# A change to a kernel

A Trainium2 kernel in Tile. Each change is traced through the code before it is run; then its result is given, and at the end why.

## The inputs

From the reference program:

~~~python
D_MODEL = 1024
BATCH = 1
SEQ = 256
DEPTH = 2
N_A = DEPTH // 2
N_B = DEPTH - N_A
CONV_WIDTH = 31
N_HEADS = 8
HEAD_DIM = 64
V_DIM = 2 * HEAD_DIM
QK_WIDTH = 2 * N_HEADS * HEAD_DIM
V_WIDTH = N_HEADS * V_DIM
N_BUCKETS = 32
MAX_DISTANCE = 128
Q_BLOCK = 128
N_EXPERTS = 16
N_GROUPS = 4
EXPERTS_PER_GROUP = N_EXPERTS // N_GROUPS
TOP_K = 2
D_EXPERT = 512
ALPHA = (2.0 * DEPTH) ** 0.25
BETA = (8.0 * DEPTH) ** -0.25
LN_EPS = 1e-5
DEPTH_2 = 1
N_META = 16
SSD_HEAD_DIM = 64
SSD_INNER = D_MODEL
SSD_HEADS = SSD_INNER // SSD_HEAD_DIM
SSD_GROUPS = 2
SSD_STATE = 128
SSD_CONV = 4
CHUNK = 128
SB_HEAD_DIM = 64
SB_WIDTH = D_MODEL
SB_HEADS = SB_WIDTH // SB_HEAD_DIM
MIX_WIDTH = SSD_INNER + SB_WIDTH
D_FF = 256 * ((8 * D_MODEL // 3 + 255) // 256)
FFN_CONV = 3
EPS = 1e-6
XBC_WIDTH = SSD_INNER + 2 * SSD_GROUPS * SSD_STATE
OFF_Z = 0
OFF_XBC = OFF_Z + SSD_INNER
OFF_DT = OFF_XBC + XBC_WIDTH
OFF_Q = OFF_DT + SSD_HEADS
OFF_K = OFF_Q + SB_WIDTH
OFF_V = OFF_K + SB_WIDTH
def setup_inputs(seed=0):
    out = dict(first_inputs(seed))
    for name, value in second_inputs(seed + 1).items():
        if name != "x":
            out[name + "_2"] = value
    return out
def setup_inputs(seed=0):
    import zlib
    import numpy as np
    out = dict(_drawn_inputs(seed))
    spreads = {}
    factors = {'b_subln_g': 2.852, 'ssd_conv_b_2': 6.832, 'ffn_conv_b_2': 8.0}
    for name, (base, spread) in spreads.items():
        noise = np.random.default_rng([zlib.crc32(name.encode()), seed]).standard_normal(out[name].shape)
        drawn = base * np.exp(spread * noise) if base else spread * noise
        out[name] = __import__('jax').numpy.asarray(drawn.astype(out[name].dtype))
    for name, factor in factors.items():
        out[name] = (out[name] * factor).astype(out[name].dtype)
    return out
~~~

## The kernel

This version passes the check below. Parts that the changes do not touch are left out, as marked.

~~~python
import math
from contextlib import ExitStack
import ml_dtypes
import numpy as np
import concourse.bass as bass
import concourse.tile as tile
from concourse import mybir
F32 = mybir.dt.float32
FR = mybir.dt.float32r
BF16 = mybir.dt.bfloat16
I32 = mybir.dt.int32
AF = mybir.ActivationFunctionType
ALU = mybir.AluOpType
AX = mybir.AxisListType
P = 128
D = 1024
KT = D // P
T = 256
TB = T // P
DEPTH = 2
CW = 31
NH = 8
N_BUCKETS = 32
MAX_DISTANCE = 128
NE = 16
NG = 4
EG = 4
DE = 512
CAP = 64
ALPHA = (2.0 * DEPTH) ** 0.25
LN_EPS = 1e-5
LAMBDA_INIT = 0.8 - 0.6 * math.exp(-0.3 * 1)
NMETA = 16
L = NMETA + T
SH = 16
EPS = 1e-6
DFF = 2816
FT = DFF // P
XT = 12
NEG = -1e30
RING2 = 16
RING3 = (4, 8)
RING4 = 8
W = dict(start=20, a=16, l0=16, lg=9, pos=(5, 8), f0=22, f1=22, l1=18, mix=20)
CONV_PE = (5, 6, 7)
TAPS = 4
# ... lines 47 to 53 stand in the diff
COLS = {
    "a": [("b_pw1", 16), ("w_dw", KT * CW), ("b_dw", KT), ("a_g", KT), ("a_b", KT)],
    "m": [("subln_g", 1), ("mix_g0", KT), ("mix_b0", KT), ("ffn_g0", KT), ("ffn_b0", KT), ("mix_g1", KT), ("mix_b1", KT),
          ("router_w", KT * NE)],
    "e": [("fin_g", KT), ("fin_b", KT), ("mix_pre", KT), ("cw", XT * 4), ("cb", XT), ("ssd_g", KT), ("sb_g", KT), ("mix_post", KT),
          ("ffn_pre", KT), ("fw", FT * 3), ("fb", FT), ("ssd_d", KT), ("w_dt", KT * 16)],
}
COL_AT = {}
for _g, _c in COLS.items():
    _n = 0
    for _name, _w in _c:
        COL_AT[_name] = (_g, _n)
        _n += _w
ROWS = [("b_pw2", D), ("mix_g0", D), ("mix_b0", D), ("ffn_g0", D), ("ffn_b0", D), ("mix_g1", D), ("mix_b1", D),
        ("ffn_post", D), ("router_b", NE), ("dt_bias", 16), ("a_log", 16), ("lam", 256)]
ROW_AT = {}
_n = 0
for _name, _w in ROWS:
    ROW_AT[_name] = (_n, _w)
    _n += _w
NROW = _n
def shape_constants():
    i = np.arange(P)
    tie = np.where(np.arange(4)[None, :] < np.arange(4)[:, None], 0.0, np.finfo(np.float32).tiny)
    last = np.ones((P, 3))
    last[:112, 2] = 0.0
    return {
        "m": {"ident": np.eye(P), "iota": np.broadcast_to(1 + np.arange(CAP), (P, CAP)), "tie": np.broadcast_to(tie.reshape(1, 16), (P, 16))},
        "mb": {"before": i[:, None] < i[None, :], "ones_b": np.ones((P, P))},
        "e": {"tri": i[:, None] <= i[None, :], "mean": np.full((P, P), 1.0 / D), "ntri": -(i[:, None] >= i[None, :]).astype(np.float32),
              "ones": np.ones((P, P)), "nones": -np.ones((P, P)), "last": last},
        "eb": {"ident_b": np.eye(P), "mgt": np.where(i[:, None] > i[None, :], NEG, 0.0), "mge": np.where(i[:, None] >= i[None, :], NEG, 0.0),
               "mge_last": np.where((i[:, None] >= i[None, 112:]) | (i[:, None] < 112), NEG, 0.0)},
    }
def bucket_onehot():
    m = np.arange(384)
    rel = 255 - m
    n = np.maximum(rel, 0)
    nf = np.maximum(n, 1).astype(np.float32)
    me = N_BUCKETS // 2
    large = me + (np.log(nf / np.float32(me)) / np.float32(math.log(MAX_DISTANCE / me)) * np.float32(N_BUCKETS - me)).astype(np.int32)
    large = np.minimum(large, N_BUCKETS - 1)
    b = np.where(n < me, n, large)
    oh = (b[None, :] == np.arange(N_BUCKETS)[:, None]) & (rel >= 0)[None, :]
    neg = np.where(rel >= 0, 0.0, NEG)[None, :]
    out = np.zeros((N_BUCKETS + 1, 384), np.float32)
    out[:N_BUCKETS] = oh
    out[N_BUCKETS:] = neg
    return out
CST, CST_AT = {}, {}
for _g, _c in shape_constants().items():
    _n = 0
    for _name, _v in _c.items():
        CST_AT[_name] = (_g, _n, _v.shape[1])
        _n += _v.shape[1]
    CST[_g] = np.concatenate([np.asarray(_v, np.float32) for _v in _c.values()], 1).astype(ml_dtypes.bfloat16 if _g.endswith("b") else np.float32)
def feat(v):
    v = np.asarray(v)
    return v.reshape(-1, P).T
def pack(I):
    g = {k: np.asarray(v) for k, v in I.items()}
    a = {}
    x = g["x"][0]
    a["x"] = x
    a["xT"] = x.T.reshape(KT, P, T).transpose(1, 0, 2)
    c = {}
    c["b_pw1"] = feat(g["a_b_pw1"][0])
    c["w_dw"] = g["a_w_dw"][0].T.reshape(KT, P, CW).transpose(1, 0, 2).reshape(P, -1)
    c["b_dw"] = feat(g["a_b_dw"][0])
    c["a_g"] = feat(g["a_ln_g"][0])
    c["a_b"] = feat(g["a_ln_b"][0])
    c["subln_g"] = g["b_subln_g"][0].reshape(P, 1)
    c["fin_g"] = feat(g["ln_ffn_g"][1])
    c["fin_b"] = feat(g["ln_ffn_b"][1])
    c["mix_pre"] = feat(g["mix_pre_g_2"][0])
    c["cw"] = g["ssd_conv_w_2"][0].T.reshape(XT, P, 4).transpose(1, 0, 2).reshape(P, -1)
    c["cb"] = feat(g["ssd_conv_b_2"][0])
    c["ssd_g"] = feat(g["ssd_norm_g_2"][0])
    c["sb_g"] = feat(g["sb_norm_g_2"][0])
# ... lines 133 to 142 left out
    c["router_w"] = g["router_w"].reshape(KT, P, NE).transpose(1, 0, 2).reshape(P, -1)
# ... lines 144 to 171 left out
    for l in range(DEPTH):
        us = []
        for p in range(NE // 2):
# ... lines 175 to 195 left out
class Net:
    LAG = LAGS[0]
    def __init__(self, tc, I, out, dbg=None):
        self.tc = tc
        self.nc = tc.nc
        self.I = I
# ... lines 202 to 205 left out
        self.live = []
# ... lines 207 to 211 left out
        self.held = {}
# ... lines 213 to 218 left out
        self.held[name] = pool.tile(list(src.shape), BF16 if name[-1] == "b" else F32, name=name)
        dma(self.held[name], src)
    def col(self, name, j=0, n=1):
        g, at = COL_AT[name]
        return self.held[f"cols_{g}"][:, at + j:at + j + n]
    def cst(self, name):
        g, at, n = CST_AT[name]
        return self.held[f"cst_{g}"][:, at:at + n]
    def row(self, name, pool, tag, late=False):
        at, n = ROW_AT[name]
# ... lines 229 to 235 left out
        return self.ps.tile([P, 512], F32, tag="ps", name=name)
    def pool(self, ctx, name, bufs, side="right", **k):
        return ctx.enter_context(self.tc.tile_pool(name=name, bufs=bufs, side=side, reuse_waits="tile", **k))
# ... lines 239 to 270 left out
    def open_ring(self, ctx, ring, n):
        self.flush()
# ... lines 273 to 276 left out
    def flush(self, lag=0):
        while len(self.used) > lag:
            r = self.used.pop(0)
            if r in self.rings and self.issued < len(self.plan) and self.retire.get(r, self.plan[self.issued][0]) == self.plan[self.issued][0]:
                self.issue(r)
    def half(self, nm, i, s):
        if not self.live:
            self.flush()
# ... lines 285 to 287 left out
        self.flush(self.LAG)
# ... lines 289 to 291 left out
    def after(self, ins, prev):
        self.tc.add_manual_dep(ins.ins, prev.ins.name, mybir.DependencyInfo(mybir.DependencyClass.NoSync, mybir.DependencyReason.DATA), reason="order")
        return ins
    def preload(self, table):
        a = self.nc.scalar
        i = a.preload_act_table_set(table) if isinstance(table, str) else a.preload_act_table(table)
        self.tc.keep_in_program_order(i)
    def warm(self, n):
        pw = self.bank("warm")
        for _ in range(n):
            m = self.nc.tensor.matmul(pw, self.warm_b, self.warm_b[:, 0:1].to_broadcast([P, 512]), start=True, stop=True)
# ... lines 303 to 317 left out
        mm(ps, lh, rh, start=first, stop=False)
        mm(ps, lh, rl, start=False, stop=False)
        mm(ps, ll, rh, start=False, stop=last)
    def rsqrt(self, v, shape, name):
# ... lines 322 to 324 left out
        yi = y.bitcast(I32)
        nc.vector.tensor_scalar(yi, v.bitcast(I32), 1, None, op0=ALU.arith_shift_right)
# ... lines 327 to 332 left out
    def rsqrt_wide(self, pm, y, n, name):
# ... lines 334 to 336 left out
        if name == "mix":
            nc.scalar.activation(y, pm, AF.Ln, bias=self.eps)
        nc.vector.tensor_scalar(v, pm, EPS, None, op0=ALU.add)
        if name != "mix":
# ... lines 341 to 355 left out
    def normalize(self, src, dst, name, table=None):
# ... lines 357 to 366 left out
        if table:
            self.preload(table)
# ... lines 369 to 388 left out
    def build(self, phases="ABCDE"):
        tc, nc = self.tc, self.nc
        self.order(phases)
        with ExitStack() as ctx:
# ... lines 393 to 399 left out
            self.preload(AF.Sigmoid)
            self.warm(W["start"])
# ... lines 402 to 422 left out
            self.flush()
            c3.close()
            self.warm(W["f0"])
            self.normalize(src, xs, "f0")
# ... lines 427 to 434 left out
            self.flush()
# ... lines 436 to 440 left out
            if "E" in phases:
                self.warm(W["f1"])
                self.normalize(src, xs, "f1")
# ... lines 444 to 446 left out
    def inject(self, name):
        xs = [self.act.tile([P, D], F32, tag=f"xacc{tb}", name=f"inj_{name}{tb}") for tb in range(TB)]
# ... lines 449 to 466 left out
    def rel_bias(self, pool):
# ... lines 468 to 477 left out
        nc.scalar.dma_start(self.vecd, vec.unsqueeze(1).to_broadcast([NH, P, 384]))
# ... lines 479 to 486 left out
    def phase_a(self, late, early, c3):
# ... lines 488 to 513 left out
        def diags():
            n = 0
            for i in range(NPE):
                for k in range(0, CW, TAPS):
                    t = e4.tile([P, 2, TAPS, P], FR, tag="dg", name=f"dg{i}_{k}")
                    at, m = i * CW + k, min(TAPS, CW - k)
                    for s, w in enumerate((wch.bitcast(F32), wcl)):
# ... lines 521 to 525 left out
                        else:
                            nc.gpsimd.tensor_tensor(t[:, s, :m], self.ident.unsqueeze(1).to_broadcast([P, m, P]),
                                                    w[:, at:at + m].unsqueeze(2).to_broadcast([P, m, P]), ALU.mult)
# ... lines 529 to 540 left out
        res = [self.act.tile([P, D], F32, tag=f"xacc{tb}", name=f"res{tb}") for tb in range(TB)]
# ... lines 542 to 574 left out
        self.preload("natural_log_exp_and_others")
# ... lines 576 to 581 left out
                nc.tensor.transpose(halves[tb][j // 4][:, j % 4 * P:(j % 4 + 1) * P], y[:, j, tb * P:(tb + 1) * P], self.ident)
        self.warm(W["a"])
        self.normalize(halves, n, "a", AF.Silu)
        early.close()
        self.open_ring(c3, "ring3", RING3[0])
        self.open_ring(c3, "ring5", RING3[1])
        sh = a.tile([P, KT, T], FR, tag="ah", name="sh")
        sl = a.tile([P, KT, T], FR, tag="al", name="sl")
        def evac(j, pt):
            s = a2.tile([P, T], F32, tag="sil", name=f"sil{j}")
            nc.scalar.activation(s, pt, AF.Silu, bias=self.col("a_b", j), scale=self.col("a_g", j))
            nc.vector.tensor_copy(sh[:, j], s)
            nc.vector.tensor_tensor(sl[:, j], s, sh[:, j].bitcast(F32), ALU.subtract)
        self.to_fm(n, evac, "s")
        for tb in range(TB):
            self.tc.keep_in_program_order(nc.vector.scalar_tensor_tensor(res[tb], res[tb], ALPHA, bp2, op0=ALU.mult, op1=ALU.add))
        self.preload("natural_log_exp_and_others")
        self.proj_q("pw2", range(4), sh, sl, lo=nc.gpsimd, done= lambda tb, nh, pp: nc.vector.tensor_tensor(
            res[tb][:, nh * 512:(nh + 1) * 512], pp, res[tb][:, nh * 512:(nh + 1) * 512], ALU.add))
        self.rows[0] = self.mix_rows(0)
        self.warm(W["l0"])
        self.norm_rows(res, "l0", AF.Sigmoid)
        late.close()
        self.open_ring(c3, "ring4", RING4)
        return res
    def proj_q(self, nm, units, ah, al, done, pp=None, lo=None):
        pp = pp or [[self.bank(f"{nm}_{tb}{nh}") for nh in range(2)] for tb in range(TB)]
        k0 = 0
        for u in units:
            w = self.unit(nm, u)
            hl = {}
            steps = [(kk, tb, nh) for kk in range(2) for tb in range(TB) for nh in range(2)]
            if u == KT // 2 - 1:
                steps.sort(key=lambda x: x[1:])
            for kk, tb, nh in steps:
                if kk not in hl:
                    hl[kk] = self.split_half(w, kk, lo=lo if not k0 else None)
                    k0 += 1
                wh, wl = hl[kk]
                k = 2 * u + kk
                s = slice(nh * 512, nh * 512 + 512)
                t = slice(tb * P, tb * P + P)
                self.mm3(pp[tb][nh], ah[:, k, t], al[:, k, t], wh[:, s], wl[:, s], k == 0, k == KT - 1)
                if k == KT - 1:
                    done(tb, nh, pp[tb][nh])
        return pp
    def mix_rows(self, l, late=True):
        return [self.row(f"mix_{c}{l}", self.yy, t, late) for c, t in (("g", "yh"), ("b", "yl"))]
    def moe(self, l, n, gname, bname, last_rings, rows):
        nc = self.nc
        with ExitStack() as ctx:
            b1 = self.pool(ctx, f"mb1_{l}", 1)
            b2 = self.pool(ctx, f"mb2_{l}", 2)
            self.LAG = LAGS[1]
            self.retire = {r: f"moe{l}" for r in last_rings}
            xacc = n
            x1 = [self.act.tile([P, D], F32, tag=f"x{tb}", name=f"x1_{l}{tb}") for tb in range(TB)]
            g_row, b_row = rows
            half = b1.tile([P, KT // 2, T], F32, tag="xe", name=f"x1T{l}")
            x1T = [half[:, 0:2], half[:, 2:4]] + [b1.tile([P, 2, T], F32, tag=t, name=f"x1T{l}{t}") for t in ("S", "sT")]
            def evac(j, pt):
                d = x1T[j // 2][:, j % 2]
                if j // 2 % 2 == 0:
                    nc.vector.tensor_scalar(d, pt, self.col(gname, j), self.col(bname, j), op0=ALU.mult, op1=ALU.add)
                else:
                    nc.scalar.activation(d, pt, AF.Identity, bias=self.col(bname, j), scale=self.col(gname, j))
            self.to_fm(n, evac, f"x1T{l}")
            lg = self.bank(f"lg{l}")
            affT = b1.tile([NE, T], F32, tag="h", name=f"affT{l}")
            rw = self.col("router_w", 0, KT * NE).rearrange("p (k e) -> p k e", k=KT)
            for k in range(KT):
                nc.tensor.matmul(lg[:NE, :T], rw[:, k], x1T[k // 2][:, k % 2], start=k == 0, stop=k == KT - 1)
            nc.scalar.activation(affT, lg[:NE, :T], AF.Sigmoid)
            pa = self.bank(f"aff{l}")
            for tb in range(TB):
                nc.tensor.transpose(pa[:, tb * NE:(tb + 1) * NE], affT[:, tb * P:(tb + 1) * P], self.ident[:NE, :NE])
            aff = pa[:, :TB * NE].rearrange("p (t e) -> p t e", t=TB)
            self.warm(W["lg"])
            for tb, eng in enumerate((nc.vector, nc.gpsimd)):
# ... lines 661 to 668 stand in the diff
                st = sts[:, p % 2]
                for tb in range(TB):
                    nc.vector.tensor_tensor(st[:, tb], self.cst("iota").unsqueeze(1).to_broadcast([P, 2, CAP]),
                                            posm[:, tb, 2 * p:2 * p + 2].unsqueeze(2).to_broadcast([P, 2, CAP]), ALU.is_equal)
                return st
            def gather(p, st):
                xe = b1.tile([P, KT, P], F32, tag="xe", name=f"xe{l}{p}")
                for h in range(2):
                    px = self.bank(f"px{l}{p}{h}").rearrange("p (k s) -> p k s", k=4)
                    for k in range(4):
                        c = slice((4 * h + k) * P, (4 * h + k + 1) * P)
                        for tb in range(TB):
                            nc.tensor.matmul(px[:, k], x1[tb][:, c], st[:, tb].rearrange("p e s -> p (e s)"), start=tb == 0, stop=tb == TB - 1)
                    if h:
                        nc.scalar.activation(xe[:, 4 * h:4 * h + 4], px, AF.Copy)
                    else:
                        nc.vector.tensor_copy(xe[:, 4 * h:4 * h + 4], px)
                return xe
            def slots(p, st):
                pt = self.bank(f"pst{l}{p}")
                sT = sTs[:, p % 2]
                gc = b2.tile([P, 1], F32, tag="gc", name=f"gc{l}{p}")
                for tb in range(TB):
                    nc.tensor.transpose(pt[:, tb * P:(tb + 1) * P], st[:, tb].rearrange("p e s -> p (e s)"), self.ident)
                for e in range(2):
                    for tb in range(TB):
                        nc.tensor.matmul(pt[64 * e:64 * e + 64, TB * P:TB * P + 1], st[:, tb, e], gates[:, tb, 2 * p + e:2 * p + e + 1], start=tb == 0, stop=tb == TB - 1)
                nc.vector.tensor_copy(sT, pt[:, :TB * P].rearrange("p (t s) -> p t s", t=TB))
                nc.vector.tensor_copy(gc, pt[:, TB * P:TB * P + 1])
                return sT, gc
            def col2(ps, a, b, ra, rb, first, last):
                nc.tensor.matmul(ps[0:64], a, ra, start=first, stop=last)
                self.upped = nc.tensor.matmul(ps[64:128], b, rb, start=first, stop=last)
            def two_halves(i, s, k):
                return [self.half(f"moe{l}", i + e, s).rearrange("p (k n) -> p k n", k=k) for e in range(2)]
            def up(p, q, xe, name):
                ps = self.bank(f"{name}{l}{p}")
                for h in range(2):
                    for s in range(2):
                        wa, wb = two_halves(12 * p + 4 * q + 2 * h, s, 2)
                        for kk in range(2):
                            k = 4 * h + 2 * s + kk
                            col2(ps, xe[:, k, 0:64], xe[:, k, 64:128], wa[:, kk], wb[:, kk], k == 0, k == KT - 1)
                return ps
            def combine(yh, yl, sT, p, last=None, tbs=range(TB)):
                pin = (lambda ins: self.after(ins, self.upped)) if last and p < 7 else lambda ins: None
                for tb in tbs:
                    for nh in range(2):
                        pc = last[tb][nh] if last else self.bank(f"pc{l}{p}{tb}{nh}")
                        s = slice(nh * 512, nh * 512 + 512)
                        pin(nc.tensor.matmul(pc, sT[:, tb], yh[:, s], start=not last, stop=False))
                        pin(nc.tensor.matmul(pc, sT[:, tb], yl[:, s], start=False, stop=not last or p == 7))
# ... lines 721 to 728 stand in the diff
            def split(tb, high, low, eng):
                xh, xl = [self.act.tile([P, D], FR, tag=t, name=f"x{c}_{l}{tb}") for c, t in (("h", high), ("l", low))]
                nc.scalar.activation(xh, xacc[tb], AF.Copy)
                eng.tensor_tensor(xl, xacc[tb], xh.bitcast(F32), ALU.subtract)
                return xh, xl
            def residual(tb, xh, xl):
                for nh in range(2):
                    s = slice(nh * 512, (nh + 1) * 512)
                    nc.tensor.matmul(sums[tb][nh], identr, xh[:, s], start=True, stop=False)
                    nc.tensor.matmul(sums[tb][nh], identr, xl[:, s], start=False, stop=False)
            for p in range(8):
                if p == 7:
                    parts = split(0, "x0", "x1", nc.gpsimd)
                pg = up(p, 0, xe, "pg")
                if p == 7:
                    sums = [[self.bank(f"sum{l}{tb}{nh}") for nh in range(2)] for tb in range(TB)]
                    residual(0, *parts)
                    parts = split(1, "xacc0", "x0", nc.vector)
                pu = up(p, 1, xe, "pu")
                if p == 7:
                    residual(1, *parts)
                h = b1.tile([P, DE], F32, tag="h", name=f"h{l}{p}")
                nc.scalar.activation(h, pg, AF.Silu)
                if p == 7:
                    self.preload("natural_log_exp_and_others")
                nc.vector.tensor_tensor(h, h, pu, ALU.mult)
# ... lines 755 to 766 stand in the diff
                    combine(*prev, sums, [0])
                pt = self.bank(f"pht{l}{p}").rearrange("p (k s) -> p k s", k=4)
                for k in range(4):
                    nc.tensor.transpose(pt[:, k], h[:, k * P:(k + 1) * P], self.ident)
                hT = b1.tile([P, 4, P], F32, tag="h", name=f"hT{l}{p}")
                nc.scalar.activation(hT[:, 0:2], pt[:, 0:2], AF.Copy)
                nc.vector.tensor_copy(hT[:, 2:4], pt[:, 2:4])
                if prev:
                    combine(*prev, sums, [1] if sums else range(TB))
                py = [self.bank(f"py{l}{p}{nh}") for nh in range(2)]
                for hh in range(2):
                    for kk in range(2):
                        wa, wb = two_halves(12 * p + 8 + 2 * hh, kk, 1)
                        k = 2 * hh + kk
                        for nh in range(2):
                            s = slice(nh * 512, nh * 512 + 512)
                            col2(py[nh], hT[:, k, 0:64], hT[:, k, 64:128], wa[:, 0, s], wb[:, 0, s], k == 0, k == 3)
                yh = self.yy.tile([P, D], FR, tag="yh", name=f"yh{l}{p}")
                yl = self.yy.tile([P, D], FR, tag="yl", name=f"yl{l}{p}")
                for nh in range(2):
                    s = slice(nh * 512, nh * 512 + 512)
                    nc.scalar.activation(yh[:, s], py[nh], AF.Copy, scale=gc)
                    nc.vector.scalar_tensor_tensor(yl[:, s], py[nh], gc, yh[:, s].bitcast(F32), op0=ALU.mult, op1=ALU.subtract)
                prev = (yh, yl, sT, p)
            combine(*prev, sums)
            if f"y{2 * l + 1}0" in self.dbg:
                for tb in range(TB):
                    t = self.act.tile([P, D], F32, tag=f"xacc{tb}", name=f"d_{l}{tb}")
                    for nh in range(2):
                        nc.vector.tensor_copy(t[:, nh * 512:(nh + 1) * 512], sums[tb][nh])
                    self.dump(f"y{2 * l + 1}{tb}", t)
        self.LAG = LAGS[0]
        return [self.act.tile([P, D], F32, tag=f"xacc{tb}", name=f"y_{l}{tb}") for tb in range(TB)], sums
    def rank(self, pool, v, n, name):
        nc = self.nc
        g = v.shape[1]
        vi = v.unsqueeze(2).to_broadcast([P, g, n, n])
        vj = v.unsqueeze(3).to_broadcast([P, g, n, n])
        tie = self.cst("tie").rearrange("p (j i) -> p j i", j=4)[:, :n, :n].unsqueeze(1).to_broadcast([P, g, n, n])
        d = pool.tile([P, g, n, n], F32, tag="h", name=f"rkd_{name}")
        nc.vector.tensor_tensor(d, vi, vj, ALU.subtract)
        nc.vector.tensor_tensor(d, d, tie, ALU.is_ge)
        rk = pool.tile([P, g, n], F32, tag=f"rk{g}", name=f"rk_{name}")
        nc.vector.tensor_reduce(rk, d, AX.X, ALU.add)
        return rk
    def route(self, l, b1, aff):
        nc = self.nc
        t1 = lambda name, shape, dt=F32, tag=None: b1.tile(shape, dt, tag=tag or name, name=f"{name}{l}")
        sel = t1("sel", [P, TB * NG, EG])
        nc.vector.tensor_tensor(sel.rearrange("p (t g) e -> p t (g e)", t=TB), aff, self.rbias.unsqueeze(1).to_broadcast([P, TB, NE]), ALU.add)
        rk = self.rank(b1, sel, EG, f"e{l}")
        top = t1("top", [P, TB * NG, EG])
        nc.vector.scalar_tensor_tensor(sel, rk, 1.5, sel, op0=ALU.is_lt, op1=ALU.mult)
        gs = t1("gs", [P, TB, NG])
        nc.vector.tensor_reduce(gs.rearrange("p t g -> p (t g)"), sel, AX.X, ALU.add)
        nc.vector.tensor_scalar(top, rk, 1.5, None, op0=ALU.is_lt)
        rg = self.rank(b1, gs, NG, f"g{l}")
        mask = t1("mask", [P, TB, NE], tag="sel")
        maskb = t1("maskb", [P, TB, NE], BF16)
        for m in (maskb, mask):
            nc.vector.scalar_tensor_tensor(m.rearrange("p t (g e) -> p (t g) e", g=NG), rg.rearrange("p t g -> p (t g)").unsqueeze(2).to_broadcast([P, TB * NG, EG]),
                                           0.5, top, op0=ALU.is_lt, op1=ALU.mult)
        pp = self.bank(f"pos{l}")
        nc.tensor.matmul(pp[:, 0:16], self.cst("before"), maskb[:, 0], start=True, stop=True)
        nc.tensor.matmul(pp[:, 16:32], self.cst("ones_b"), maskb[:, 0], start=True, stop=False)
# ... lines 832 to 856 stand in the diff
            w = self.yy.tile([P, D], F32, tag="yl", name="ovw")[:, :512]
            nc.sync.dma_start(w, units[bass.ds(p * 12 + i, 1), :, kk * 512:(kk + 1) * 512].rearrange("o p n -> p (o n)"))
# ... lines 859 to 864 stand in the diff
                    pt = self.bank("ovt").rearrange("p (k s) -> p k s", k=4)
                    for k in range(4):
                        nc.tensor.transpose(pt[:, k], x1[tb][:, (4 * h + k) * P:(4 * h + k + 1) * P], self.ident)
                    nc.vector.tensor_copy(xT[:, 4 * h:4 * h + 4], pt)
                with tc.For_i(0, NE // 2) as p:
                    for s in range(2):
                        pq = []
                        for q in range(2):
                            ps = self.bank(f"ov{q}")
                            for k in range(KT):
                                nc.tensor.matmul(ps, xT[:, k], chunk(p, 4 * q + 2 * (k // 4) + s, k % 4), start=k == 0, stop=k == KT - 1)
                            pq.append(ps)
                        hh = self.yy.tile([P, 2, DE], F32, tag="yh", name="ovh")
                        h, hT = hh[:, 0], hh[:, 1].rearrange("p (k s) -> p k s", k=4)
                        nc.scalar.activation(h, pq[0], AF.Silu)
                        nc.vector.tensor_tensor(h, h, pq[1], ALU.mult)
                        pt = self.bank("ovt").rearrange("p (k s) -> p k s", k=4)
                        for k in range(4):
                            nc.tensor.transpose(pt[:, k], h[:, k * P:(k + 1) * P], self.ident)
                        nc.vector.tensor_copy(hT, pt)
                        for nh in range(2):
                            ps = self.bank("ovy")
                            for k in range(4):
# ... lines 888 to 894 stand in the diff
        nc = self.nc
        late, early = ExitStack(), ExitStack()
        a = self.pool(late, "pcl", 1)
        self.wsp = self.pool(late, "wspc", 3)
        e1 = self.pool(early, "pce", 1)
        if self.vecd is None:
            self.rel_bias(e1)
        e2 = self.pool(early, "pce2", 2)
        e4 = self.pool(early, "pce4", 4)
        g_row = self.row("ffn_g0", self.yy, "yh")
        b_row = self.row("ffn_b0", self.yy, "yl")
        top = ExitStack()
        ex = self.pool(top, "pcx", 1)
        xh = ex.tile([P, KT, T], FR, name="cxh")
        xl = ex.tile([P, KT, T], FR, name="cxl")
        def evac(j, pt):
            t = e4.tile([P, 384], F32, tag="e", name=f"xt{j}")[:, :T]
            self.moved = nc.scalar.activation(t, pt, AF.Identity, bias=self.col("ffn_b0", j), scale=self.col("ffn_g0", j))
            nc.vector.tensor_copy(xh[:, j], t)
            (nc.gpsimd if j in (1, 3, 5) else nc.vector).tensor_tensor(xl[:, j], t, xh[:, j].bitcast(F32), ALU.subtract)
        w0 = self.unit("wk", 0)
        ahead = [self.split_half(w0, 0, nc.gpsimd, self.rooted), self.split_half(w0, 1, nc.vector, self.scaled)]
        self.to_fm(n, evac, "x2T")
        first = [(nc.vector, self.moved)]
        lp = self.row("lam", e1, "lam").rearrange("p (a b d) -> p a b d", a=2, b=2)
        lpp = e1.tile([P, 2, 64], F32, name="lpp")
        le = self.tiny.tile([P, 2], F32, tag="le", name="le")
        nlam = e1.tile([P, 1], F32, name="nlam")
        gl = e1.tile([P, 1], F32, name="gl")
        xacc = n
        def dense(nm, u, done):
            w = None if ahead else self.unit(nm, u)
            if nm == "wk":
                pb = self.bank(f"{nm}{u}").rearrange("p (s t) -> p s t", s=2)
            for s in range(2):
                if nm == "wq":
                    pb = {s: self.bank(f"{nm}{u}{s}")[:, :T]}
                wh, wl = [t.rearrange("p (k m) -> p k m", k=KT) for t in (ahead.pop(0) if ahead else self.split_half(w, s, *first.pop() if first else ()))]
                for k in range(KT):
                    self.mm3(pb[:, s] if nm == "wk" else pb[s], wh[:, k], wl[:, k], xh[:, k], xl[:, k], k == 0, k == KT - 1)
                if nm == "wq":
                    done(s, pb[s])
            if nm == "wk":
                done(slice(0, 2), pb)
        V = [e1.tile([P, D], F32, name=f"V{tb}") for tb in range(TB)]
        def values(nh):
            pp = [self.bank(f"wv{nh}{tb}") for tb in range(TB)]
            for u in range(2):
                w = self.unit("wv", 2 * nh + u)
                for s in range(2):
                    wh, wl = [t.rearrange("p (k m) -> p k m", k=2) for t in self.split_half(w, s)]
                    for kk in range(2):
                        k = 4 * u + 2 * s + kk
                        for tb in range(TB):
                            t = slice(tb * P, tb * P + P)
                            self.mm3(pp[tb], xh[:, k, t], xl[:, k, t], wh[:, kk], wl[:, kk], k == 0, k == KT - 1)
            for tb in range(TB):
                nc.scalar.activation(V[tb][:, nh * 512:(nh + 1) * 512], pp[tb], AF.Copy)
        def project(u):
            kq = []
            for nm in ("wk", "wq"):
                t = e2.tile([P, 2, T], F32, tag=nm, name=f"{nm}T{u}")
                dense(nm, u, lambda s, pb: nc.scalar.activation(t[:, s], pb, AF.Copy))
                kq.append(t)
            return kq
        def bias(u):
            bt = e2.tile([P, 2, 256], F32, tag="bt", name=f"bt{u}")
            nc.scalar.dma_start(bt, bass.AP(tensor=self.vecd.tensor, offset=self.vecd.offset + 2 * u * P * 384 + P - 1, ap=[[383, P], [P * 384, 2], [1, 256]]))
            return bt
        def scores(u, kt, qt):
            bt = bias(u)
            pbs = {}
            for b in range(2):
                for hh in range(2):
                    pbs[hh, b] = self.bank(f"sc{u}{hh}{b}")
                for q in range(2):
                    for hh in range(2):
                        r = slice(64 * hh, 64 * hh + 64)
                        pb = pbs[hh, b]
# ... lines 974 to 980 left out
            for b in range(2):
                for hh in range(2):
# ... lines 983 to 987 left out
                    nc.vector.tensor_reduce(m[:, 0:1], e[:, :256], AX.X, ALU.max, negate=True)
                    nc.vector.tensor_reduce(m[:, 1:2], e[:, 256:], AX.X, ALU.max, negate=True)
# ... lines 990 to 1012 left out
        def attend(u, pTs):
# ... lines 1014 to 1027 left out
            nc.vector.tensor_tensor(o.rearrange("p q h d -> p (q h) d"), po.rearrange("p q h d -> p (q h) d"),
                                    r.unsqueeze(2).to_broadcast([P, 4, P]), ALU.mult)
# ... lines 1030 to 1040 left out
        nc.vector.tensor_reduce(le, lpp, AX.X, ALU.add)
# ... lines 1042 to 1047 left out
        for tb in range(TB):
            self.tc.keep_in_program_order(nc.vector.scalar_tensor_tensor(xacc[tb], n[tb], ALPHA, g_row, op0=ALU.mult, op1=ALU.mult))
            nc.vector.scalar_tensor_tensor(xacc[tb], b_row, ALPHA, xacc[tb], op0=ALU.mult, op1=ALU.add)
# ... lines 1051 to 1058 left out
        t1 = flipped(1, p1)
        p2 = scores(2, *kq)
        o1 = attend(1, t1)
# ... lines 1062 to 1064 left out
        top.close()
# ... lines 1066 to 1069 left out
        add = lambda tb, nh, pp: nc.vector.tensor_tensor(
            xacc[tb][:, nh * 512:(nh + 1) * 512], pp, xacc[tb][:, nh * 512:(nh + 1) * 512], ALU.add)
        pp = self.proj_q("wo", range(0, 1), oh, ol, add)
        finish(2, o2)
        t3 = flipped(3, p3)
        self.proj_q("wo", range(1, 2), oh, ol, add, pp)
        o3 = attend(3, t3)
        self.proj_q("wo", range(2, 3), oh, ol, add, pp)
# ... lines 1078 to 1080 left out
        self.proj_q("wo", range(3, 4), oh, ol, add, pp)
        self.rows[1] = self.mix_rows(1, False)
        self.warm(W["l1"])
        self.norm_rows(xacc, "l1", AF.Sigmoid)
        late.close()
        self.open_ring(c3, "ring4", RING4)
        return xacc
    def second(self, n):
        tc, nc = self.tc, self.nc
        self.flush()
# ... lines 1091 to 1110 left out
    def mixer(self, ctx, n, hT, xih, xil, e1):
# ... lines 1112 to 1151 left out
        def dense(done, at=0, n=L, nm="win", rhs=None):
# ... lines 1153 to 1167 left out
        def conv(t, dst):
            def done(pb):
# ... lines 1170 to 1176 left out
                st["silu"] = nc.scalar.activation(dst, dst, AF.Silu)
# ... lines 1178 to 1209 left out
        def ssd_dt():
# ... lines 1211 to 1222 left out
            v.tensor_tensor(x, pd[:, :3 * SH].rearrange("p (c h) -> p c h", c=3), st["rt"].unsqueeze(2).to_broadcast([P, 3, SH]), ALU.mult)
            v.tensor_tensor(x, x, db.unsqueeze(1).to_broadcast([P, 3, SH]), ALU.add)
# ... lines 1225 to 1236 left out
            v.tensor_tensor(dt, dt, self.cst("last").unsqueeze(2).to_broadcast([P, 3, SH]), ALU.mult)
            self.tc.keep_in_program_order(nc.scalar.activation(al, al, AF.Exp))
            v.scalar_tensor_tensor(Adt, dt, -1.0, al.unsqueeze(1).to_broadcast([P, 3, SH]), op0=ALU.mult, op1=ALU.mult)
            self.dump("dt", dt)
        def ssd_decay():
            pa = self.bank("pacs")
            W = 3 * SH
            mm(pa[:, 0:W], tri, Adt.rearrange("p c h -> p (c h)"), start=True, stop=True)
            mm(pa[:, W:W + 2 * SH], ones, Adt[:, 0:2].rearrange("p c h -> p (c h)"), start=True, stop=True)
            v3 = lambda a, b: pa[:, a:b].rearrange("p (c h) -> p c h", h=SH)
            nc.vector.tensor_scalar(nA, v3(0, W), -1.0, None, op0=ALU.mult)
            nc.vector.tensor_tensor(dec, v3(W, W + 2 * SH), nA[:, 0:2], ALU.add)
            nc.vector.tensor_copy(cdec, pa[:, W + SH:W + 2 * SH])
# ... lines 1250 to 1277 left out
        def xtrans(j):
# ... lines 1279 to 1283 left out
            nc.vector.tensor_tensor(Xdt[:, :, s].rearrange("p c (h d) -> p c h d", h=2), px[:, :3 * P].rearrange("p (c h d) -> p c h d", c=3, h=2),
                                    dt[:, :, hs].unsqueeze(3).to_broadcast([P, 3, 2, 64]), ALU.mult)
        def xdecay(j):
            s = slice(j * P, (j + 1) * P)
            hs = slice(2 * j, 2 * j + 2)
            for c in range(2):
                nc.gpsimd.tensor_tensor(Xdd[c][:, s].rearrange("p (h d) -> p h d", h=2), Xdt[:, c, s].rearrange("p (h d) -> p h d", h=2),
                                        dec[:, c, hs].unsqueeze(2).to_broadcast([P, 2, 64]), ALU.mult)
        prev = [self.act.tile([P, D], F32, tag=f"xacc{c}", name=f"prev{c}") for c in range(2)]
        def states(g):
# ... lines 1294 to 1297 left out
            nc.scalar.activation(prev[0][:, s], ps[0], AF.Copy)
            v3 = lambda t: t.rearrange("p (h d) -> p h d", h=8)
            nc.vector.tensor_tensor(v3(prev[1][:, s]), v3(ps[0]), cdec[:, 8 * g:8 * g + 8].unsqueeze(2).to_broadcast([P, 8, 64]), ALU.mult)
            nc.vector.tensor_tensor(prev[1][:, s], ps[1], prev[1][:, s], ALU.add)
        tiles = [(8, BC[:, 0]), (9, BC[:, 1]), (10, BC[:, 2]), (11, BC[:, 3])] + [(t, xs[:, t]) for t in range(KT)]
# ... lines 1303 to 1345 left out
        def ssd_head(h):
# ... lines 1347 to 1352 left out
            if i == 0:
                yd[j] = self.bank(f"yd{j}")
                for c, (q, w) in enumerate(QC[1:]):
                    mm(yd[j][:, q + YO:q + YO + w], prev[c][:, j * P:(j + 1) * P], BC[:, 2 + g, q + M0:q + M0 + w], start=True, stop=True)
# ... lines 1357 to 1378 left out
        def sb_scores(h):
# ... lines 1380 to 1383 left out
            add = dict(start=False, stop=True, skip_group_check=True)
# ... lines 1385 to 1399 left out
        def sb_sum(h, e):
            z = zs[h]
            add = dict(start=False, stop=True, skip_group_check=True)
# ... lines 1403 to 1406 left out
            mm(z[:, N1 - N2:N1 + N2].rearrange("p (r n) -> p r n", r=2)[:, :, N2 - N3:], nones, e[:, N1 + N2:].unsqueeze(1).to_broadcast([P, 2, N3]), **add)
# ... lines 1408 to 1423 left out
        def zdone(j):
            def done(pb):
# ... lines 1426 to 1428 left out
                st["silu"] = nc.scalar.activation(zf, zf, AF.Silu)
# ... lines 1430 to 1457 left out
        self.preload(AF.Silu)
# ... lines 1459 to 1491 left out
    def plan_next(self):
        if not self.live:
            self.flush()
        nm, i = self.live[0][:2]
        return nm, i
    def ffn(self, hT, mixT, e1):
        nc = self.nc
        with ExitStack() as ctx:
            f1 = self.pool(ctx, "f1", 1)
# ... lines 1501 to 1504 left out
            g_row = self.row("ffn_post", f1, "g_row")
            rm = f1.tile([P, NM], F32, name="rm")
            rf = f1.tile([P, NM], F32, name="rf")
            self.warm(W["mix"])
            self.rsqrt_wide(self.pmm, rm, NM, "mix")
# ... lines 1510 to 1515 left out
            sums = [f1.tile([P, NM], F32, name=f"sqa_f{i}") for i in range(2)]
# ... lines 1517 to 1561 left out
            def rms_f():
# ... lines 1563 to 1567 left out
                self.preload(AF.Gelu_apprx_tanh)
# ... lines 1569 to 1580 left out
            def finish(tb):
                ss = self.tiny.tile([P, 2], F32, tag="fss", name=f"fss{tb}")
                o = f1.tile([P, D], F32, tag=f"o{tb}", name=f"o{tb}")
# ... lines 1584 to 1617 left out
    I = {}
    for name, v in arrays.items():
        I[name] = nc.dram_tensor(f"in_{name}", v.shape, mybir.dt.from_np(v.dtype), kind="ExternalInput").ap()
# ... lines 1621 to 1625 left out
~~~

## The check

Each version is built for the chip and then run in the instruction-level simulator with its race detector on. The run must end, and the outputs must be finite and agree with the reference within bounds. A version can fail by a data race, a semaphore race, a deadlock, NaN or inf, wrong values, a read of memory that it has not written, or a refusal by the build. The simulator fills memory that was never written with NaN and refuses most reads of bytes that still belong to an earlier tile. Tile gives a tile its slot at its first write; tiles of one tag take their slots in the order in which the code first writes them, while other ready work may be reordered; a deadlock over slots is found when the kernel is built.

## Change 1, to the kernel above

~~~diff
--- before.py
+++ after.py
@@ -47,7 +47,6 @@
 POOL_LO = (4, 11)
 DIAGS = 5
 LO_DVE = 4
-OVER = 2
 LAGS = (6, 2, 2)
 M0 = NMETA - 2
 NM = L - M0
@@ -661,8 +660,7 @@
                 self.affine(eng, x1[tb], n[tb], g_row, b_row)
             for tb in range(TB):
                 self.tc.keep_in_program_order(nc.scalar.activation(xacc[tb], x1[tb], AF.Copy, scale=ALPHA))
-            posm, weights = self.route(l, b1, aff)
-            self.preload(AF.Silu)
+            posm, nmax, weights = self.route(l, b1, aff)
             sts = b1.tile([P, 2, TB, 2, CAP], F32, tag="S", name=f"S{l}")
             sTs = b1.tile([P, 2, TB, P], FR, tag="sT", name=f"sT{l}")
             def select(p):
@@ -721,8 +719,10 @@
                         if not last:
                             nc.vector.tensor_tensor(xacc[tb][:, s], pc, xacc[tb][:, s], ALU.add)
             st = select(0)
+            self.overflow(l, b1, x1, weights, nmax, xacc)
+            self.preload(AF.Silu)
             xe = gather(0, st)
-            gates, gov, nmax = weights()
+            gates = weights(False)
             prev = sums = None
             identr = b1.tile([P, P], FR, name=f"identr{l}")
             nc.vector.tensor_copy(identr, self.ident)
@@ -755,12 +755,6 @@
                 sT, gc = slots(p, st)
                 if p < 7:
                     st = select(p + 1)
-                if p == OVER:
-                    if prev:
-                        combine(*prev)
-                        prev = None
-                    self.flush()
-                    self.overflow(l, b1, x1, gov, nmax, xacc)
                 if p < 7:
                     xe = gather(p + 1, st)
                 if sums:
@@ -832,25 +826,27 @@
         nc.tensor.matmul(pp[:, 16:32], self.cst("before"), maskb[:, 1], start=False, stop=True)
         nc.tensor.matmul(pp[:, 32:48], self.cst("ones_b"), maskb[:, 0], start=True, stop=False)
         nc.tensor.matmul(pp[:, 32:48], self.cst("ones_b"), maskb[:, 1], start=False, stop=True)
+        nmf = t1("nmf", [P, 1])
+        nc.vector.tensor_reduce(nmf, pp[:, 32:48], AX.X, ALU.max)
+        nmax = t1("nmax", [P, 1], I32)
+        nc.vector.tensor_copy(nmax, nmf)
         posm = t1("posm", [P, TB, NE])
         nc.vector.scalar_tensor_tensor(posm, pp[:, 0:32].rearrange("p (t e) -> p t e", t=TB), 1.0, mask, op0=ALU.add, op1=ALU.mult)
         self.warm(W["pos"][l])
-        def weights():
+        def weights(over):
             gsum = t1("gsum", [P, TB])
             gates = t1("gates", [P, TB, NE])
             nc.vector.tensor_tensor(gates, aff, mask, ALU.mult)
             nc.vector.tensor_reduce(gsum, gates, AX.X, ALU.add)
             nc.vector.reciprocal(gsum, gsum)
             nc.vector.tensor_tensor(gates, gates, gsum.unsqueeze(2).to_broadcast([P, TB, NE]), ALU.mult)
-            gov = t1("gov", [P, TB, NE], tag="top")
-            nc.vector.scalar_tensor_tensor(gov, posm, CAP + 0.5, gates, op0=ALU.is_gt, op1=ALU.mult)
-            nmf = t1("nmf", [P, 1])
-            nc.vector.tensor_reduce(nmf, pp[:, 32:48], AX.X, ALU.max)
-            nmax = t1("nmax", [P, 1], I32)
-            nc.vector.tensor_copy(nmax, nmf)
-            return gates, gov, nmax
-        return posm, weights
-    def overflow(self, l, b1, x1, gov, nmax, xacc):
+            if over:
+                gov = t1("gov", [P, TB, NE], tag="top")
+                nc.vector.scalar_tensor_tensor(gov, posm, CAP + 0.5, gates, op0=ALU.is_gt, op1=ALU.mult)
+                return gov
+            return gates
+        return posm, nmax, weights
+    def overflow(self, l, b1, x1, weights, nmax, xacc):
         nc, tc = self.nc, self.tc
         units = self.I[f"moe{l}"]
         def chunk(p, i, kk):
@@ -859,6 +855,7 @@
             return w
         count = nc.values_load(nmax[0:1, 0:1], min_val=0, max_val=T)
         with tc.If(count > CAP):
+            gov = weights(True)
             for tb in range(TB):
                 xT = b1.tile([P, KT, P], F32, tag="xe", name="ovx")
                 for h in range(2):
@@ -888,7 +885,7 @@
                                 nc.tensor.matmul(ps, hT[:, k], chunk(p, 8 + 2 * (k // 2) + s, 2 * (k % 2) + nh), start=k == 0, stop=k == 3)
                             x = xacc[tb][:, nh * 512:(nh + 1) * 512]
                             nc.vector.scalar_tensor_tensor(x, ps, gov[:, tb, s:s + 1], x, op0=ALU.mult, op1=ALU.add)
-                    sh = b1.tile([P, NE - 2], F32, tag="sel", name="ovsh")
+                    sh = b1.tile([P, NE - 2], F32, tag="h", name="ovsh")
                     nc.vector.tensor_copy(sh, gov[:, tb, 2:])
                     nc.vector.tensor_copy(gov[:, tb, :NE - 2], sh)
     def attention(self, n, c3):
~~~

### Trace

1. The hunks in diff order.
 - Constant `OVER = 2` goes.
 - `moe`: `route` now returns `posm, nmax, weights`; `self.preload(AF.Silu)` leaves its place before `sts`.
 - `moe` after `select(0)`: `self.overflow(...)` then the Silu preload, then `gather(0, st)`, then `gates = weights(False)`. Touched: tags `xe`, `h`, `yh`, `yl`, `gsum`, `gates`, `top`, PSUM tag `ps`, `xacc`.
 - Main loop: the `p == OVER` block (combine, `prev = None`, `flush`, overflow) goes.
 - `route`: `nmf`/`nmax` are computed before `posm`; `weights(over)` makes `gsum`, `gates`, and only with `over` the tile `gov` (tag `top`).
 - `overflow`: `gov = weights(True)` inside `tc.If`; `ovsh` moves from tag `sel` to tag `h`.

2. Names. `nmax` is written by `nc.vector.tensor_copy(nmax, nmf)` from `nmf`, itself reduced from `pp[:, 32:48]`. Those 16 columns are written by two matmuls, `ones_b` with `maskb[:, 0]` (start) and `maskb[:, 1]` (stop), printed above the reduce. `gates` is read first in `slots(0)`, after `weights(False)`. The closure `slots` sees `gates` as before. The only printed use of `OVER` is in the removed block; left-out lines cannot be checked for another.

3. Is the early reduce legal? `tensor_reduce(nmf, pp[:, 32:48], ...)` has one PSUM input and an SBUF output on VectorE, which is allowed. The copy F32 to I32 carries integers up to 256, within `max_val=T`. Groups in `pp`: columns 0:16, 16:32 and 32:48 run one after another, each finished before the next `start=True`; clearing bits leaves finished data alone. That sequence is unchanged.

4. Lifetime of `mask`. It lies in tag `sel`, one slot in `mb1`. `weights(False)` now reads `mask` after the overflow. Would `ovsh` in `sel` have collided? Yes: its write would need the slot of a tile still to be read. The new line gives it `tag="h"`, so `mask` keeps its slot through both calls.

5. Is slot `h` free at the overflow? Earlier holders: `affT`, last read by the two transposes into `pa`; `rkd_e`, then `rkd_g`, each last read by its `tensor_reduce`. All precede the If. The next holder outside is `h` for p = 0, written after `up(0, ...)`. Inside the If, `ovsh` for tb = 0 is written and read in each loop trip, then again for tb = 1. Size: 14 floats, 56 bytes, under the 2048 bytes of `h`. The inner `h, hT` of the overflow come from `self.yy` tag `yh`, a different pool. No holder outlives its successor.

6. Slot `xe`. Its first holder `half` (x1T, k = 0..3) is last read by the router matmuls. `ovx` for tb = 0 and tb = 1 follows, then `xe` of `gather(0)`. In the old order `overflow` stood at p = 2 between `up` reads of `xe` and `gather(3)`. Now the call stands before `xe = gather(0, st)`, so no gathered tile is live. Had the call come after the gather, the slot would have been held across it; the line order excludes that.

7. Tags `gsum`, `gates`, `top`. Inside the If: `gates` is written from `aff`, `mask`, normalised, read by `gov`; last reader is that `scalar_tensor_tensor`. Outside, `weights(False)` allocates a second `gates` and `gsum`. Is the single slot released in between? Nothing after the If names the inner tiles, since `gov` is local and `gates` is rebound inside the closure. `gov` takes the slot of `top`, last read in building `mask`. If the branch is skipped, the outer pair is written all the same, so `slots` never reads conditional data.

8. PSUM. `aff` is a view of bank `pa`, now held across the If, because `weights(False)` reads it later. Banks asked for inside: `ovt`; per half `ov0`, `ov1`; `ovt`; `ovy`. At most two or three are live with `pa` and a finished `warm`. The `ps` pool's buffer count is in left-out lines, but `up`, `slots` and the p = 7 stretch hold four `sum` banks plus `pu`, `pt` and two `py`: the pool must exceed what this place needs. VectorE reads of `pa` and TensorE writes go to different banks, as two live tiles do not share one.

9. `yy` slots. `yh`/`yl` are last held by `g_row`/`b_row`, read by the two `affine` calls for `x1`, before the If. No `prev` exists yet, so the removed `combine(*prev)` is not needed to free `yh`/`yl` of p = 1.

10. What went with the removed block? `prev = None` skipped the ordinary combine at p = 2. Now at p = 2, `prev` = (yh, yl, sT, 1), `sums` is None, and `combine(*prev, sums, range(TB))` runs after `hT`, reading `sTs[:, 1]`; `slots(2)` wrote `sTs[:, 0]`. `yh` for p = 2 is written after that combine in code order. Each p from 0 to 6 is combined once and p = 7 at the end: no contribution is dropped or doubled.

11. `self.flush()` removed. Are ring prefetches stranded across the If? Before `moe`, `open_ring(c3, "ring4", RING4)` begins with `self.flush()`, and no `half` call stands in `moe` before `overflow`; `two_halves` first runs in `up(0, ...)`. So no used half is pending from `moe` itself. Lines 273 to 276 are left out, but no printed line uses a half in between. Prefetches already traced wait only on earlier readers, none of them beyond the If.

12. `xacc`. It is written as ALPHA * x1 by ScalarE for both blocks; the overflow then adds `gov`-scaled results, and later `combine` adds the rest. Previously the adds for p = 0, 1 came first; only fp32 summation order differs. At p = 7 `split` copies `xacc`, with all adds traced earlier.

13. Overflow values: `gov` = (posm > 64.5) * gates, while `select` matches iota 1..64, so slots above 64 go to the overflow alone. Shift: `sh` holds `gov[:, tb, 2:]` and is copied back to columns 0..13, once per p. Neither `posm` nor the outer `gates` is altered.

14. Activation table. Silu is used inside the If while the preload stands after it. On entry the sigmoid set is active. Could Silu meet a wrong table? The Trainium skill, in "ScalarE: Activation LUTs", states that a compiler pass puts a load before every activation that needs one, though a missing entry would give silent garbage. After the join the explicit preload fixes the state on both paths, before the first outer Silu on `pg`. How the builder handles a load inside a branch is not printed; this remains a small doubt.

15. Weighing. No certain fault appears. The riskiest new access is the late read of `mask` and `aff` by `weights(False)` across the If, closed for `mask` by `tag="h"` on `ovsh` and for `aff` by its own live bank. Second is Silu in the branch with the preload behind it. The forecast is that the version builds, runs and agrees with the reference.

Verdict before the run: it passes the check (chance of passing: 80 in 100).

### Result

The version deadlocked.

~~~text
DeadlockException: Deadlock detected!
Tile ov0_1863 (needed by I-1851, BassTileLoopBlock from kernel.py::866) is waiting for a slot of tag 'ps' of pool 'ps' (bufs=8); only 1 of that tag's slots is held (by aff0_1753), but this control-flow block can't start until as many are free as its body uses.
If the tiles on a line above must be live at the same time, raise bufs= for their tag or give some of them another tag.
  line 1619, in kernel: with tile.TileContext(nc) as tc:
~~~

## Trying a fix

The message says that `ov0`, asked for by the loop block at line 866, needs a slot of tag `ps` (bufs=8), that `aff0` holds 1, and that the block waits for as many free slots as its body uses. One trip of `tc.For_i` asks for five banks per `s` (`ov0`, `ov1`, `ovt`, two `ovy`), ten in all, so its body likely uses all 8. `aff` is a view of that bank. The change places `self.overflow` before `gates = weights(False)`, whose `tensor_tensor(gates, aff, mask, ALU.mult)` is a read after the loop, so the bank cannot be released. One repair is to end every PSUM read of `aff` before the branch. An SBUF copy in `route` serves both calls and keeps their places. `pp` is already finished there.

~~~diff
--- before.py
+++ after.py
@@ -833,9 +833,11 @@
         posm = t1("posm", [P, TB, NE])
         nc.vector.scalar_tensor_tensor(posm, pp[:, 0:32].rearrange("p (t e) -> p t e", t=TB), 1.0, mask, op0=ALU.add, op1=ALU.mult)
+        kept = t1("kept", [P, TB, NE], tag="rk8")
+        nc.vector.tensor_copy(kept, aff)
         self.warm(W["pos"][l])
         def weights(over):
             gsum = t1("gsum", [P, TB])
             gates = t1("gates", [P, TB, NE])
-            nc.vector.tensor_tensor(gates, aff, mask, ALU.mult)
+            nc.vector.tensor_tensor(gates, kept, mask, ALU.mult)
             nc.vector.tensor_reduce(gsum, gates, AX.X, ALU.add)
             nc.vector.reciprocal(gsum, gsum)
~~~

The last read of the `aff` bank becomes the copy before the branch, so all 8 banks can be free for the loop. `kept` has 32 floats, the size of the first `rank` result in tag `rk8`, whose last reader is the `top` write; no SBUF is added and the overflow body does not use that tag. The remaining risks are another block wait that this one hid and the Silu table load around the branch; both look smaller than the chance of passing. Chance of passing: 80 in 100.

The patched version passed the check.

The run confirms that the copy into `kept` before the branch lets the schedule finish, and that the early overflow then passes; the patched version was not run on a chip. The patch cures the fault and keeps every line of the change's placing. It costs one more VectorE copy per `route` and keeps slot `rk8` taken across the branch. The printed code shows no second place to mend.

## Why change 1 failed

The rule is the message's, for a tag whose tiles in the block's body are all new, as those of `ps` are in this loop: a control-flow block starts only when as many slots of that tag are free as its body uses. A bank whose later read has to stay behind the block, as here, cannot be released before it, so it must be counted against that number.

Before change 1, `gates, gov, nmax = weights()` stood before the loop over p, so `aff` had been read for the last time well ahead of the block at `p == OVER`. That order protected these lines.

On a chip. The build stops while the instructions are being ordered, so no program exists and nothing reaches a chip.

The trace in hindsight. Step 8 went wrong. It saw that `aff` is "held across the If", then counted "at most two or three" live banks inside, as if a block drew its slots one by one like straight code. The rule counts the slots that the body uses, and the loop's own list of `bank` calls exceeds the tag's slots. Against such a body, any bank held from outside had to be suspected. Its conclusion that the pool "must exceed what this place needs" was false as well.

Step 15 then named the late read of `aff` among the riskiest and closed it with "its own live bank", which is the very condition of the deadlock.

Step 10 examined the removed block for lost sums but did not name the protection that the old place of `weights()` gave. Step 6 checked the one-slot tag `xe` across the block and found it clear; the `ps` tag needed the same test, with every slot counted.

To carry over. When a change moves a Tile control-flow block ahead of other code, list each tile written before the block and read after it, and compare the slots left in its tag with the number that the block's body uses, not with the peak of live tiles. That number can be as high as the count of tiles of the tag that the body asks for, capped at the tag's `bufs`.
